# A change to a kernel

A Trainium2 kernel in raw Bass. Each change is traced through the code before it is run; then its result is given, and at the end why.

## The inputs

From the reference program:

~~~python
D_MODEL = 1024
BATCH = 1
SEQ = 512
DEPTH = 4
DEC_BATCH = 8
DEC_SEQ = 1
PAST_LEN = 256
PAGE_SIZE = 128
N_MIXERS = 3
POOL_WINDOWS = (2, 4, 8, 16)
N_POOL_GROUPS = len(POOL_WINDOWS)
POOL_GROUP = D_MODEL // N_POOL_GROUPS
POOL_HIST = max(POOL_WINDOWS) - 1
CONV_WIDTH = 31
CONV_HIST = CONV_WIDTH - 1
N_HEADS = 8
HEAD_DIM = D_MODEL // N_HEADS
QK_DIM = HEAD_DIM // 2
D_FF = -(-8 * D_MODEL // (3 * 256)) * 256
QBLOCK = 128
NORM_EPS = 1e-6
MASK_VALUE = -1e30
N_POOL_LAYERS = len(range(0, DEPTH, N_MIXERS))
N_CONV_LAYERS = len(range(1, DEPTH, N_MIXERS))
N_ATTN_LAYERS = len(range(2, DEPTH, N_MIXERS))
kernel_name = "pool_conv_diffattn_hybrid_step"
~~~

The reference program's inputs, by name, type and shape:

~~~text
x_prompt: float32 [1, 512, 1024]
x_sample: float32 [8, 1, 1024]
state_pool: float32 [2, 8, 15, 1024]
state_conv: float32 [1, 8, 30, 1024]
cache_k: float32 [1, 20, 128, 8, 2, 64]
cache_v: float32 [1, 20, 128, 8, 128]
page_table: int32 [8, 2]
norm_mix: float32 [4, 1024]
norm_ffn: float32 [4, 1024]
pool_w: float32 [2, 4, 256, 256]
pool_scale: float32 [2, 1024]
conv_w_in: float32 [1, 1024, 2048]
conv_b_in: float32 [1, 2048]
conv_dw: float32 [1, 31, 1024]
conv_dw_b: float32 [1, 1024]
conv_ln_g: float32 [1, 1024]
conv_ln_b: float32 [1, 1024]
conv_w_out: float32 [1, 1024, 1024]
conv_b_out: float32 [1, 1024]
attn_w_qkv: float32 [1, 1024, 3072]
attn_q_norm: float32 [1, 64]
attn_k_norm: float32 [1, 64]
attn_lq1: float32 [1, 64]
attn_lk1: float32 [1, 64]
attn_lq2: float32 [1, 64]
attn_lk2: float32 [1, 64]
attn_subln: float32 [1, 128]
attn_w_o: float32 [1, 1024, 1024]
ffn_w_gate: float32 [4, 1024, 2816]
ffn_w_up: float32 [4, 1024, 2816]
ffn_w_down: float32 [4, 2816, 1024]
~~~

## The kernel

This version passes the check below. Parts that the changes do not touch are left out, as marked.

~~~python
import math
from contextlib import ExitStack
import numpy as np
import concourse.bass as bass
from concourse import mybir
F32 = mybir.dt.float32
F32R = mybir.dt.float32r
I32 = mybir.dt.int32
ALU = mybir.AluOpType
ACT = mybir.ActivationFunctionType
AX = mybir.AxisListType
P = 128
D = 1024
KT = D // P
# ... lines 15 to 20 stand in the diff
PAST, PAGE = 256, 128
WINDOWS = (2, 4, 8, 16)
# ... lines 23 to 28 left out
FH = 11
PLAIN = 4
PAIRS_OF = (range(0, FH - PLAIN), range(FH - PLAIN, 2 * FH - PLAIN))
PAIRS = 2 * FH - PLAIN
LOADS, DOWN, DOWN_M = [], [], []
# ... lines 34 to 47 left out
UNIT, TILE = {}, {}
_u = _m = 0
for _name, _units, _tiles in ORDER:
    UNIT[_name], TILE[_name] = _u, _m
    _u, _m = _u + _units, _m + _tiles
UNITS = _u
V_MIX, V_FFN, V_PSCALE, V_BIN, V_DWB, V_LNG, V_LNB, V_BOUT, V_DW, V_QN, V_KN, V_SUB = (
# ... lines 55 to 62 left out
    return 32 * (b % 4) + HEADS * (b // 4) + h
KEY_BANKS = DEC * HEADS // 2
TURN_BANK = (0, 1, 2, 0, 1, 2, 3, 1)
def key_takes(n):
    return n // 3 + 1 if n % 3 == 2 else 2 * (n // 3) + n % 3 + 1
class At:
    def __init__(self, start, step=0, i=None):
        self.start, self.step, self.i = start, step, i
    def __add__(self, k):
        return At(self.start + k, self.step, self.i)
    @property
    def v(self):
        return self.start if self.i is None else self.i * self.step + self.start
    def slot(self, depth):
        assert self.step % depth == 0
        return self.start % depth
    def turn(self, depth):
        assert self.step % depth == 0
        return At(self.start // depth, self.step // depth, self.i)
def raw_of(n):
    off = 0
    for layer in range(4):
# ... lines 85 to 92 left out
def tile_of(t, m):
    if m.i is None:
        return t[:, m.start, :]
    return t[:, bass.ds(m.v, 1), :].rearrange("p o c -> p (o c)")
# ... lines 97 to 135 left out
def trunk_step(nc, x_prompt, x_sample, state_pool, state_conv, cache_k, cache_v, page_table,
# ... lines 137 to 143 left out
    with ctx:
        place = [16512]
        def fixed(name, shape, dt=F32):
            t = nc.alloc_sbuf_tensor_at(name, shape, dt, offset=place[0])
            place[0] += (4 * int(np.prod(shape[1:])) + 31) // 32 * 32
            return t
        def overlay(start):
            at = [start]
            def take(name, shape, dt=F32):
                t = nc.alloc_sbuf_tensor_at(name, shape, dt, offset=at[0])
                at[0] += (4 * int(np.prod(shape[1:])) + 31) // 32 * 32
                take.end = at[0]
                return t
# ... lines 157 to 164 stand in the diff
        sqacc = fixed("sqacc", [P, T])
        sq = fixed("sq", [P, 2, T])
        raw = fixed("raw", [P, 4, 1024])
        w_hi = [fixed(f"w_hi{s}", [P, 1024], F32R) for s in range(2)]
        w_lo = [fixed(f"w_lo{s}", [P, 1024], F32R) for s in range(2)]
        const = fixed("const", [P, N_CONST])
        vec = fixed("vec", [P, 379])
        avg = fixed("avg", [P, P])
# ... lines 173 to 178 left out
        lam_tmp = fixed("lam_tmp", [P, QK + 4])
        stage_at = place[0]
        stage = fixed("stage", [P, D])
        temps_at = place[0]
        take = overlay(temps_at)
        g_buf = take("g_buf", [P, 2, T])
        sg_buf = take("sg_buf", [P, 2, T])
        u_buf = take("u_buf", [P, T])
# ... lines 187 to 195 stand in the diff
        xt = take("xt", [P, 3, 4, HALF])
        xt_hi = take("xt_hi", [P, 3, 4, HALF], F32R)
        block0 = take("block0", [P, 2, 512], F32R)
        xn0_lo = nc.alloc_sbuf_tensor_at("xn0_lo", [P, KT, HALF], F32R, offset=xt_at - 2 * 4 * KT * HALF)
        xt_lo = nc.alloc_sbuf_tensor_at("xt_lo", [P, 3, 4, HALF], F32R, offset=xt_at)
        arena_end = arena_at + 2 * 4 * FT * T
        assert take.end <= arena_end
        early = [nc.alloc_sbuf_tensor_at(f"early{n}", [P, 2, 512], F32R, offset=arena_at + (5 + 2 * n) * 4 * T) for n in range(2)]
        take = overlay(h_lo_at + 5 * 4 * T)
# ... lines 205 to 207 left out
        take = overlay(xin_at)
# ... lines 209 to 213 left out
        take = overlay(stage_at)
        w_sum = take("w_sum", [P, 4, 512])
        begun = [take(f"begun{n}", [P, HALF]) for n in range(3)]
        with_t1 = take("with_t1", [P, HALF])
        silu2 = take("silu2", [P, T])
        gate_n = nc.alloc_sbuf_tensor_at("gate_n", [P, T], F32, offset=stage_at + 4 * 4 * 512)
        up2, h2 = (take(n, [P, T]) for n in ("up2", "h2"))
        up_1 = up2[:, HALF:T]
        assert take.end <= arena_at
        assert arena_end <= nc.sbuf_usable_end
        assert 4 * 4 * D <= arena_at - stage_at
# ... lines 225 to 232 stand in the diff
        gain_rows = take("gain_rows", [P, D])
# ... lines 234 to 252 left out
        take = overlay(mixer_at)
# ... lines 254 to 266 left out
        take = overlay(arena_at)
# ... lines 268 to 274 left out
        act_in = g_buf
        gate_s = sg_buf
        take = overlay(temps_at)
# ... lines 278 to 280 left out
        take = overlay(mixer_at)
# ... lines 282 to 302 left out
        take = overlay(head_at)
# ... lines 304 to 308 left out
        take = overlay(temps_at)
# ... lines 310 to 316 left out
        take = overlay(xin_at)
# ... lines 318 to 321 left out
        take = overlay(arena_at)
# ... lines 323 to 330 left out
        acc = nc.alloc_psum_tensor("acc", [P, 4, 512], F32)
# ... lines 332 to 335 left out
        def sem(name):
            return ctx.enter_context(nc.semaphore(name))
        landed = [sem(f"landed{s}") for s in range(4)]
# ... lines 339 to 345 stand in the diff
        tp_full, tp_taken = sem("tp_full"), sem("tp_taken")
# ... lines 347 to 390 left out
        XS = ((xn0, xn0_hi, xn0_lo, slice(0, 4)), (xn0, xn0_hi, xn0_lo, slice(4, 8)), (xt, xt_hi, xt_lo, 1),
              (xt, xt_hi, xt_lo, 0), (xt, xt_hi, xt_lo, 2))
        XS = [(own[:, k], hi[:, k], lo[:, k]) for own, hi, lo, k in XS]
# ... lines 394 to 412 left out
        def halves(t):
            return t.rearrange("p (h c) -> p h c", h=2)
# ... lines 415 to 421 left out
        def _(sp):
            def into_raw(slot, src, cols):
                sp.dma_start(raw[:, slot, 0:cols].rearrange("p (k c) -> p k c", c=src.shape[-1]), src).then_inc(landed[slot], 16)
# ... lines 425 to 433 left out
            def load_ffn(layer):
# ... lines 435 to 438 left out
                def down_tile(half, d):
                    k0, k1 = ((0, 6), (6, FH))[d % 2]
# ... lines 441 to 469 left out
            def shifted(j):
# ... lines 471 to 474 left out
                for f in range(16 if j < 3 else BY_SP):
                    to, src = shift(j, f)
                    sp.dma_start(to, src).then_inc(glu_in[j % 2], 16)
            table = [[None, None] for b in range(DEC)]
            for i in range(KT):
                for half in range(2):
                    table[i][half] = sp.value_load(page_table[i:i + 1, half:half + 1], min_val=0, max_val=cache_k.shape[1] - 1)
                    load(At(UNIT["conv_in"] + 2 * i + half), tiles(conv_w_in[0], 0, KT, slice(half * D + i * P, half * D + (i + 1) * P)))
                if i == 0:
                    sp.wait_ge(units_done, UNIT["conv_in"])
# ... lines 485 to 493 left out
                load(At(UNIT["conv_out"] + i), tiles(conv_w_out[0], 0, KT, slice(i * P, (i + 1) * P)))
# ... lines 495 to 497 left out
            def page(dst, cache, b, landed_sem):
                for j in range(2):
                    sp.dma_start(dst[:, j, :], cache[0, bass.ds(table[b][j], 1)].rearrange("o p h d -> p (o h d)")).then_inc(landed_sem, 16)
            ck = cache_k.rearrange("l n p h c d -> l n p h (c d)")
            for h in range(HEADS):
                for j in range(3):
                    load(At(UNIT["qkv"] + 3 * h + j), tiles(attn_w_qkv[0], 0, KT, slice(j * D + h * P, j * D + (h + 1) * P)))
                if h == 0:
                    sp.wait_ge(units_done, UNIT["qkv"])
# ... lines 507 to 510 left out
                load(At(UNIT["w_o"] + i), tiles(attn_w_o[0], 0, KT, slice(i * P, (i + 1) * P)))
            sp.wait_ge(units_done, UNIT["w_o"])
# ... lines 513 to 515 left out
            sp.wait_ge(split_lo, UNIT["w_o"] + 2)
# ... lines 517 to 529 left out
                load(At(UNIT["w_o"] + i), tiles(attn_w_o[0], 0, KT, slice(i * P, (i + 1) * P)))
# ... lines 531 to 536 left out
            tb = TP["end"] + 2 * (KT - 1)
# ... lines 538 to 542 left out
            sp.wait_ge(last_stored, 32)
            sp.wait_ge(moved, 48)
# ... lines 545 to 569 stand in the diff
                pe.wait_ge(rstd_ready, r)
                for h in range(2):
                    last = pe.matmul(pair[:, h, 0:HALF], avg[:], sqacc[:, h * HALF:(h + 1) * HALF], start=True, stop=True)
                last.then_inc(mean_ready, 1)
            def first_unit(n, m, r, xi):
                def before(k):
# ... lines 576 to 582 stand in the diff
                if b >= 2:
                    pe.wait_ge(tp_taken, b - 1)
                to = bank[b % 2]
                for cols, src in parts:
                    rows_n, cols_n = src.shape[0], src.shape[-1]
                    last = pe.transpose(to[0:cols_n, cols:cols + rows_n], src, ident[0:rows_n, 0:rows_n])
# ... lines 589 to 602 left out
            def pool(q):
# ... lines 604 to 622 left out
                def group(g):
# ... lines 624 to 626 left out
                    for mt in range(2):
                        m = At(m0 + 2 * g + mt)
                        if m.start >= 2:
                            pe.wait_ge(evacuated, m.start - 1)
                        elif q == 0:
# ... lines 632 to 638 stand in the diff
                    pe.wait_ge(bands_in, 32)
                    pe.wait_ge(evacuated, m0 - 1)
# ... lines 641 to 643 left out
                    turn_tile(2, TILE["ffn2"], KT - 1)
# ... lines 645 to 704 left out
                last.then_inc(tp_full, 1)
            def ffn(layer):
# ... lines 707 to 713 stand in the diff
                    hi, lo = block_w(J - PAIRS * layer, b)
                    _, x_hi, x_lo = XS[b]
                    for k in range(4):
                        cols = slice(k * P, (k + 1) * P)
                        for t, (w, v) in enumerate(((hi, x_hi), (hi, x_lo), (lo, x_hi))):
# ... lines 719 to 721 left out
                def seven_blocks(j, tiles_done):
                    J = PAIRS * layer + j
                    if j >= 2:
                        pe.wait_ge(h_ready, FT * layer + PLAIN + j - 1)
# ... lines 726 to 731 left out
                    pe.wait_ge(evacuated, tiles_done)
# ... lines 733 to 742 left out
                def down(half, i):
                    for c in range(4):
                        d, m = at(u + DOWN[half] + 2 * c, 8, i), at(m0 + DOWN_M[half] + c, 4, i)
# ... lines 746 to 752 stand in the diff
                    for j in PAIRS_OF[half]:
                        seven_blocks(j, m0 + DOWN_M[half])
# ... lines 755 to 762 left out
            def turn_tile(layer, m0, m):
                pe.wait_ge(evacuated, m0 + DOWN_M[1] + m + 1)
# ... lines 765 to 771 left out
            def stacked(j, to):
# ... lines 773 to 776 left out
                for r in range(ROUNDS):
                    rows = P if r < ROUNDS - 1 else 32 * (SHIFTS - 1)
                    for c in range(4):
                        last = pe.matmul(to[32 * c:32 * c + 32, :], diag_z[j % 3][0:rows, r, c, :],
                                         glu_z[j % 2][0:rows, c, SHIFTS * r:SHIFTS * r + SEQ], start=r == 0, stop=r == ROUNDS - 1)
                last.then_inc(tile_stacked, 1)
            def conv_mixer():
                u, m0 = UNIT["conv_in"], TILE["conv_in"]
                for i in range(KT):
                    for half in range(2):
                        n = 2 * i + half
# ... lines 788 to 794 stand in the diff
                        if n == 14:
# ... lines 796 to 842 left out
                pe.wait_ge(evacuated, m0)
                assert u % 2 == 0 and m0 % 2 == 0
                for k in range(KT + 2):
                    for i, t in ((0, k), (1, k - 2)):
                        if 0 <= t < KT:
                            if i == 0:
# ... lines 849 to 866 stand in the diff
                def stats(i):
# ... lines 868 to 925 left out
                def turn_keys(n0, n1):
                    for n in range(n0, n1):
                        b, p = divmod(n, 4)
                        if n == 0:
                            pe.wait_ge(evacuated, TILE["w_o"])
# ... lines 931 to 960 left out
                def step_of(h, j, mid, end):
# ... lines 962 to 964 left out
                    elif h < HEADS:
# ... lines 966 to 972 stand in the diff
                def if_head(g, do, *piece):
                    if 0 <= g < HEADS:
                        do(g, *piece)
                for h in range(HEADS + 2):
# ... lines 977 to 983 left out
                    def end():
# ... lines 985 to 996 left out
                    def end():
# ... lines 998 to 1010 left out
                    def end():
# ... lines 1012 to 1052 left out
                def half_unit(i, h):
                    n, m = At(UNIT["w_o"] + i), At(TILE["w_o"] + i)
                    for k in range(KT):
                        if (i, h, k) == (1, 0, 4):
                            pe.wait_ge(os_scaled, 1)
# ... lines 1058 to 1064 stand in the diff
                for i in range(2):
                    half_unit(i, 0)
                pe.wait_ge(mix_lo_ok, MIX["attn"] + 1 + HEADS)
# ... lines 1068 to 1074 stand in the diff
            batch(0, [(k * DEC, xs_rows[:, k * P:(k + 1) * P]) for k in range(KT)])
# ... lines 1076 to 1078 left out
            for k in range(4):
                start_tile(1 + k, k, acc[:, k, :], 0)
# ... lines 1081 to 1089 left out
        def _(act):
# ... lines 1091 to 1095 left out
            def split(n, cols=1024):
                q = raw_of(n)
                act.wait_ge(landed[q.slot(4)], (q.turn(4).v + 1) * 16)
                if n.start >= 2:
                    act.wait_ge(units_done, (n + -1).v)
                act.activation(w_hi[n.slot(2)][:, 0:cols], raw[:, q.slot(4), 0:cols], ACT.Copy).then_inc(split_hi, 1)
            def squares(r, m, c):
                if r > 1 or m.start >= 2:
                    act.wait_ge(sq_added, m.v + (8 * r - 9))
                act.activation(sq[:, c % 2, :], tile_of(x, m), ACT.Square).then_inc(sq_ready, 1)
            def updated(r, tile0, m, c, gain):
                act.wait_ge(evacuated, (m + (tile0 + 1)).v)
                squares(r, m, c)
                if gain is not None:
                    g = vec[:, gain + m.start:gain + m.start + 1] if m.i is None else vec[:, bass.ds((m + gain).v, 1)]
                    act.activation(tile_of(xin_hi, m), tile_of(x, m), ACT.Copy, scale=g).then_inc(xin_hi_ok, 1)
            def token_scale(r):
                act.wait_ge(mean_ready, r)
                step(act.activation(halves(lnb[:]), pair[:, :, 0:HALF], ACT.Ln, bias=eps[:]))
                act.activation(rstd[:], lnb[:], ACT.Exp, scale=-0.5).then_inc(rstd_ready, 1)
            def take_batch(b, dst, src):
                act.wait_ge(tp_full, b + 1)
                act.activation(dst, src, ACT.Copy).then_inc(tp_taken, 1)
            def pool(q):
# ... lines 1120 to 1130 left out
                def high_next(m):
                    act.wait_ge(evacuated, TILE[f"pool{q}"] + m + 1)
                    g = V_FFN + 24 * q + m
                    act.activation(xin_hi[:, m, :], x[:, m, :], ACT.Copy, scale=vec[:, g:g + 1]).then_inc(xin_hi_ok, 1)
# ... lines 1135 to 1171 left out
                act.activation(mix_hi[:, :, SEQ:T], smp_diff[:], ACT.Copy).then_inc(mix_hi_ok, 1)
# ... lines 1173 to 1200 left out
            def ffn(layer):
# ... lines 1202 to 1210 left out
                def x_high(b):
# ... lines 1212 to 1214 left out
                    own, hi, _ = XS[b]
                    act.activation(hi, own, ACT.Copy).then_inc(xs_hi_ok, 1)
                def high(j, b):
                    q, J = raw_of_pair(layer, j), PAIRS * layer + j
                    if b < 2:
                        act.wait_ge(landed[q.slot(4)], (q.turn(4).v + 1) * 16)
                    elif b == 6:
                        act.wait_ge(landed[(q + 1).slot(4)], ((q + 1).turn(4).v + 1) * 16)
# ... lines 1223 to 1225 left out
                def h_high(f):
                    act.wait_ge(h_ready, FT * layer + f + 1)
                    act.activation(h_hi[:, f % FH, :], h2[:], ACT.Copy).then_inc(h_hi_ok, 1)
# ... lines 1229 to 1350 left out
            def conv_mixer():
# ... lines 1352 to 1395 left out
                for f in range(BY_SP, 16):
                    to, src = shift(3, f)
# ... lines 1398 to 1409 left out
                for k in range(KT):
# ... lines 1411 to 1414 left out
                    act.activation(mix_hi[:, k, :], conv[:, k, :], ACT.Copy).then_inc(mix_hi_ok, 1)
# ... lines 1416 to 1418 left out
            def attention():
                u, m0 = UNIT["qkv"], TILE["qkv"]
                token_scale(4)
                def norm(i, dst):
                    act.wait_ge(nrm_ready, i + 1)
                    act.activation(halves(dst[:]), pair[:, :, 0:HALF], ACT.Ln, bias=eps[:]).then_inc(nrm_ln, 1)
                    act.wait_ge(nrm_ln, i + 1)
                    act.activation(dst[:], dst[:], ACT.Exp, scale=-0.5).then_inc(nrm_exp, 1)
                def square(i, src, m):
                    act.wait_ge(evacuated, m + 1)
# ... lines 1429 to 1451 left out
                def take_head(h):
# ... lines 1453 to 1455 left out
                    act.activation(mix_hi[:, h, 0:SEQ], acc[:, TURN_BANK[h], :], ACT.Copy, scale=sub_gain[:]).then_inc(mix_hi_ok, 1)
                for h in range(HEADS + 2):
# ... lines 1458 to 1461 left out
                    if 1 <= h <= HEADS:
# ... lines 1463 to 1465 left out
                        for j, to in enumerate((k_tok, v_tok)):
                            act.activation(to[:, g % 2], pair[:, j, :].rearrange("p (b c) -> p b c", b=4), ACT.Copy).then_inc(t_taken, 1)
# ... lines 1468 to 1558 left out
        def _(dve):
# ... lines 1560 to 1564 left out
            def split(n, cols=1024):
                dve.wait_ge(split_hi, (n + 1).v)
                if n.start >= 2:
                    dve.wait_ge(units_done, (n + -1).v)
                dve.tensor_tensor(w_lo[n.slot(2)][:, 0:cols], raw[:, raw_of(n).slot(4), 0:cols],
# ... lines 1570 to 1576 stand in the diff
                dve.scalar_tensor_tensor(tile_of(xin_lo, m), tile_of(x, m), g, tile_of(xin_hi, m).bitcast(F32),
                                         ALU.mult, ALU.subtract).then_inc(xin_lo_ok, 1)
            def pool(q):
                u, m0, mix = UNIT[f"pool{q}"], TILE[f"pool{q}"], MIX[f"pool{q}"]
                gain = V_MIX + 24 * q
                band = POOL_IN[q][3]
                def low(m):
                    dve.wait_ge(mix_hi_ok, mix + m + 1 + (m > 1))
                    dve.scalar_tensor_tensor(mix_lo[:, m, 0:SEQ], pair[:, m % 2, :], vec[:, gain + m:gain + m + 1],
                                             mix_hi[:, m, 0:SEQ].bitcast(F32), ALU.mult, ALU.subtract).then_inc(mix_lo_ok, 1)
                def update(m):
                    if m % 4 == 3:
                        dve.wait_ge(units_done, u + m // 4 + 1)
                    else:
                        dve.wait_ge(tile_done, 6 * q + 3 * (m // 4) + m % 4 + 1)
# ... lines 1592 to 1598 stand in the diff
                def state_rows(q):
                    dve.wait_ge(gains_in[q], 32)
                    x_tok, xs_tok, _, _, out = POOL_IN[q]
                    for here, rows, col in ((slice(96, P), x_tok[96:P, 3, :], 3), (slice(0, DEC), xs_tok[:], 4)):
# ... lines 1603 to 1608 left out
                if q == 0:
                    for b in range(2, 4):
                        dve.wait_ge(rows_in[b], 16)
                        dve.tensor_tensor_reduce(out=ss_junk[:, b, :], in0=x_rows[:, b, :], in1=x_rows[:, b, :], scale=1.0, scalar=0.0,
                                                 op0=ALU.mult, op1=ALU.add, accum_out=tok[:, SS + b:SS + b + 1]).then_inc(ss_ready, 1)
# ... lines 1614 to 1623 left out
                if q:
                    dve.wait_ge(tp_taken, TP["end"])
# ... lines 1626 to 1684 left out
            def ffn(layer):
# ... lines 1686 to 1697 left out
                def x_low(b):
# ... lines 1699 to 1701 left out
                    own, hi, lo = XS[b]
                    dve.tensor_tensor(lo, own, hi.bitcast(F32), ALU.subtract).then_inc(xs_lo_ok, 1)
                def w_sum_2(j):
                    q, J = raw_of_pair(layer, j), PAIRS * layer + j
                    gate, up = (raw[:, (q + g).slot(4), :] for g in range(2))
                    for g in range(2):
                        dve.wait_ge(landed[(q + g).slot(4)], ((q + g).turn(4).v + 1) * 16)
                    if J:
                        dve.wait_ge(blk_lo, 7 * J - 2)
                    dve.tensor_tensor(w_sum[:, 0, :], up[:, 0:512], up[:, 512:1024], ALU.add).then_inc(w_summed, 1)
# ... lines 1712 to 1714 left out
                def w_sum_4(j):
# ... lines 1716 to 1719 left out
                    dve.tensor_tensor(w_sum[:, 3, :], raw[:, q.slot(4), 512:1024], w_sum[:, 1, :], ALU.subtract).then_inc(w_summed, 1)
                def low(j, b):
                    dve.wait_ge(blk_hi, 7 * (PAIRS * layer + j) + b + 1)
                    hi, lo = block_w(j, b)
                    dve.tensor_tensor(lo, block_of(b, raw_of_pair(layer, j)), hi.bitcast(F32), ALU.subtract).then_inc(blk_lo, 1)
                def h_low(f):
                    dve.wait_ge(h_hi_ok, FT * layer + f + 1)
                    dve.tensor_tensor(h_lo[:, f % FH, :], h2[:], h_hi[:, f % FH, :].bitcast(F32), ALU.subtract).then_inc(h_lo_ok, 1)
                for c in range(PLAIN):
                    n, f = At(u + 2 * c), FT * layer + c
                    if c + 1 == PLAIN:
                        w_sum_2(0)
                        w_sum_4(0)
# ... lines 1733 to 1739 stand in the diff
                        for b in range(4):
                            low(0, b)
# ... lines 1742 to 1744 left out
                    if c + 2 == PLAIN:
                        x_low(1)
                        x_low(2)
                    if c == 1:
                        dve.wait_ge(x_scaled, layer + 1)
                        dve.wait_ge(stored, 16 * STORED[("pool0", "conv", "attn", "pool1")[layer]])
                        for to, a, b, made in ((xt[:, 0], xn1[:, 0:4], xn0[:, 0:4], 0), (xt[:, 1], xn1[:, 4:8], xt[:, 0], 1),
                                         (xt3[:], xn0[:, 4:8], xt[:, 1], 2), (xt[:, 2], xn1[:, 4:8], xn1[:, 0:4], 0)):
                            if made:
# ... lines 1754 to 1760 stand in the diff
                        for b in (5, 6):
                            x_low(b)
                            low(0, b)
                    dve.wait_ge(sg_ready, f + 1)
                    dve.wait_ge(evacuated, m0 + 2 * c + 2)
                    dve.tensor_tensor(h2[:], up2[:], silu2[:], ALU.mult).then_inc(h_ready, 1)
                    if c + 1 < PLAIN:
# ... lines 1768 to 1779 left out
                def join(j, ahead, last):
                    J, f = PAIRS * layer + j, PLAIN + j
                    gate_0, only_t1, gate_1 = (block_bank(J, b) for b in (1, 3, 5))
                    for b in range(7):
                        dve.wait_ge(blk_done, 7 * J + b + 1)
                        if b == 1:
                            dve.wait_ge(begun_ok, 3 * J + 1)
                            dve.wait_ge(h_ready, FT * layer + f)
                            dve.tensor_tensor(silu2[:, 0:HALF], gate_0, begun[0][:], ALU.add).then_inc(joined, 1)
                        if b == 3:
                            dve.wait_ge(begun_ok, 3 * J + 2)
                            dve.tensor_tensor(with_t1[:], only_t1, begun[1][:], ALU.add).then_inc(joined, 1)
                        if b == 4:
                            dve.wait_ge(begun_ok, 3 * J + 3)
                            dve.tensor_tensor(up_1, only_t1, begun[2][:], ALU.add).then_inc(joined, 1)
                        if b == 5:
                            dve.wait_ge(joined, 4 * J + 2)
                            dve.tensor_tensor(silu2[:, HALF:T], gate_1, with_t1[:], ALU.add).then_inc(joined, 1)
                        if b == 6:
# ... lines 1799 to 1801 left out
                            dve.tensor_tensor(h2[:, 0:HALF], block_bank(J, 6), silu2[:, 0:HALF], ALU.mult).then_inc(h_ready, 1)
# ... lines 1803 to 1812 left out
                def down_first():
                    for c in range(KT):
# ... lines 1815 to 1818 left out
                        else:
                            w_sum_2(j)
                            w_sum_4(j)
# ... lines 1822 to 1828 stand in the diff
                            for b in (5, 6):
                                low(j, b)
                            w_sum_2(j + 1)
                def down(i):
                    for c in range(4):
                        n, m = at(u + DOWN[1] + 2 * c, 8, i), at(c, 4, i)
                        last = i != 0 and c == 3 if layer >= 2 else False
# ... lines 1836 to 1843 stand in the diff
                                dve.wait_ge(sq_ready, 48)
                                dve.wait_ge(sq_added, 47)
                                dve.tensor_tensor(sqacc[:], sqacc[:], sq[:, 1, :], ALU.add).then_inc(sq_added, 1)
# ... lines 1847 to 1868 left out
            def conv_mixer():
# ... lines 1870 to 1879 left out
                def taps(f0, f1):
                    for f in range(f0, f1):
# ... lines 1882 to 1888 left out
                        else:
                            ins = dve.scalar_tensor_tensor(out, glu[:, i, w:w + SEQ], tap, tap_sum, ALU.mult, ALU.add)
# ... lines 1891 to 1894 left out
                for i in range(KT):
                    n = At(u + 2 * i)
# ... lines 1897 to 1908 stand in the diff
                    dve.scalar_tensor_tensor(glu[:, i, HIST_C:HIST_C + T], act_in[:, 0, :], vec[:, V_BIN + i:V_BIN + i + 1],
                                             gate_s[:, i % 2, :], ALU.add, ALU.mult).then_inc(glu_ready, 1)
# ... lines 1911 to 1916 left out
                dve.tensor_tensor(sq[:, 1, 0:SEQ], conv[:, 0, 0:SEQ], conv[:, 1, 0:SEQ], ALU.add).then_inc(conv_summed, 1)
                dve.wait_ge(conv_summed, 1)
                dve.tensor_tensor(sq[:, 1, 0:SEQ], sq[:, 1, 0:SEQ], conv[:, 3, 0:SEQ], ALU.add).then_inc(conv_summed, 1)
# ... lines 1920 to 1925 left out
                dve.tensor_tensor(conv[:, k, SEQ:T], conv[:, k, SEQ:T], sample_bias(k), ALU.add).then_inc(conv_s_ready, 1)
# ... lines 1927 to 1929 left out
                dve.tensor_tensor(conv[:, k, SEQ:T], conv[:, k, SEQ:T], sample_bias(k), ALU.add).then_inc(conv_s_ready, 1)
                dve.wait_ge(conv_s_ready, 2)
                dve.tensor_tensor(sq[:, 1, SEQ:T], conv[:, 0, SEQ:T], conv[:, 1, SEQ:T], ALU.add).then_inc(conv_summed, 1)
                dve.wait_ge(conv_summed, 3)
                dve.tensor_tensor(sq[:, 1, SEQ:T], sq[:, 1, SEQ:T], conv[:, 3, SEQ:T], ALU.add).then_inc(conv_summed, 1)
                dve.wait_ge(cmean, 1)
                for k in range(KT):
                    dve.tensor_tensor(halves(conv[:, k, :]), halves(conv[:, k, :]), acc[:, 0:2, 0:HALF], ALU.subtract).then_inc(cent, 1)
                dve.wait_ge(crstd, 1)
                for j in range(KT + 2):
                    if j < KT:
                        dve.tensor_tensor(glu[:, j, 0:T], conv[:, j, :], sq[:, 0, :], ALU.mult).then_inc(cnorm, 1)
                    if j >= 2:
                        k = j - 2
                        dve.wait_ge(mix_hi_ok, MIX["conv"] + k + 1)
                        dve.tensor_tensor(mix_lo[:, k, :], conv[:, k, :], mix_hi[:, k, :].bitcast(F32), ALU.subtract).then_inc(mix_lo_ok, 1)
# ... lines 1946 to 1953 stand in the diff
                u, m0 = UNIT["qkv"], TILE["qkv"]
                dve.wait_ge(rstd_ready, 5)
                def project(h, j, dst):
                    n = At(u + 3 * h + j)
                    dve.wait_ge(units_done, (n + 1).v)
                    if h:
                        if j < 2:
                            dve.wait_ge(qkn_ready, 2 * h)
# ... lines 1962 to 1968 stand in the diff
                    dve.wait_ge(bias_ready, g + 1)
# ... lines 1970 to 2122 left out
                for t in range(2):
                    here = slice(SEQ + 4 * t, SEQ + 4 * t + 4)
                    ins = dve.scalar_tensor_tensor(mix_lo[:, :, here],
                                                   bank7[:, 0:R].rearrange("p (g u h) -> p u h g", g=4, u=4)[:, t], sub_gain[:],
                                                   mix_hi[:, :, here].bitcast(F32), ALU.mult, ALU.subtract)
                ins.then_inc(mix_lo_ok, 1)
# ... lines 2129 to 2135 stand in the diff
            ffn(0)
            conv_mixer()
            ffn(1)
            attention()
            ffn(2)
            pool(1)
            ffn(3)
        @block.gpsimd
        def _(pool_e):
            def add_squares(r):
                for m in range(KT - (r == 6)):
# ... lines 2147 to 2151 left out
                    else:
                        pool_e.wait_ge(sq_added, 8 * r + m - 8)
                        pool_e.tensor_tensor(sqacc[:], sqacc[:], sq[:, m % 2, :], ALU.add).then_inc(sq_added, 1)
# ... lines 2155 to 2159 left out
            def state_rows(q):
                out = POOL_IN[q][4]
                if q:
                    pool_e.wait_ge(units_done, UNIT["pool1"])
# ... lines 2164 to 2197 left out
            for q in range(2):
# ... lines 2199 to 2211 left out
                for t, i in enumerate(POOL_TILES):
                    out = conv[:, i, 0:SEQ]
                    for w in range(1, TAPS):
# ... lines 2215 to 2225 left out
                        pool_e.tensor_tensor(out, out, prod_p[:, p % 3, :], ALU.add).then_inc(prod_added, 1)
# ... lines 2227 to 2237 left out
                def save(dst, h, src):
                    to = dst[:].rearrange("p (g u h) -> p h u g", g=4, u=4)
                    pool_e.tensor_copy(to[:, h, 0:2, :], src[:, SEQ:T].rearrange("p (u g) -> p u g", u=2)).then_inc(saved_s, 1)
# ... lines 2241 to 2243 left out
                pool_e.wait_ge(units_done, UNIT["qkv"])
                for h in range(HEADS + 1):
                    if h < HEADS:
                        if h >= 2:
                            pool_e.wait_ge(s_taken, 3 * (h - 1))
                        pool_e.tensor_scalar(bias_h[:, h % 2, :], const[:, C_DIST:C_DIST + SEQ], 2.0 ** -(h + 1) / SCALE, 0.0,
                                             ALU.mult, ALU.add).then_inc(bias_ready, 1)
                        pool_e.wait_ge(evacuated, TILE["qkv"] + 3 * h + 3)
# ... lines 2252 to 2315 left out
~~~

## The check

Each version is built for the chip and then run in the instruction-level simulator with its race detector on. The run must end, and the outputs must be finite and agree with the reference within bounds. A version can fail by a data race, a semaphore race, a deadlock, NaN or inf, wrong values, a read of memory that it has not written, or a refusal by the build. The simulator fills memory that was never written with NaN and refuses most reads of bytes that still belong to an earlier tile.

## Change 1, to the kernel above

~~~diff
--- before.py
+++ after.py
@@ -15,6 +15,9 @@
 SEQ, DEC = 512, 8
 T = SEQ + DEC
 HALF = T // 2
+BANK = 512
+FIRST = 282
+REST = T - FIRST
 FF = 2816
 FT = FF // P
 HEADS, QK = 8, 64
@@ -157,8 +160,8 @@
             return take
         x = fixed("x", [P, KT, T])
         xin_at = place[0]
-        xin_hi = fixed("xin_hi", [P, KT, T], F32R)
-        xin_lo = fixed("xin_lo", [P, KT, T], F32R)
+        xin = fixed("xin", [P, 2, KT, T], F32R)
+        xin_hi, xin_lo = xin[:, 0], xin[:, 1]
         rstd_at = place[0]
         rstd = fixed("rstd", [P, T])
         lnb = fixed("lnb", [P, T])
@@ -187,9 +190,9 @@
         h_buf = take("h_buf", [P, 2, T])
         arena_at = take.end
         take = overlay(arena_at)
-        h_hi = take("h_hi", [P, FH, T], F32R)
-        h_lo_at = take.end
-        h_lo = take("h_lo", [P, FH, T], F32R)
+        h_lo_at = arena_at + 4 * FH * T
+        h_both = take("h_both", [P, 2, FH, T], F32R)
+        h_hi, h_lo = h_both[:, 0], h_both[:, 1]
         xn0 = take("xn0", [P, KT, HALF])
         xn0_hi = take("xn0_hi", [P, KT, HALF], F32R)
         xt_at = take.end
@@ -225,8 +228,8 @@
         ident = const[:, C_ID:C_ID + P]
         blk = const[:, C_BLK:C_BLK + P]
         take = overlay(arena_at)
-        mix_hi = take("mix_hi", [P, KT, T], F32R)
-        mix_lo = take("mix_lo", [P, KT, T], F32R)
+        mix_both = take("mix_both", [P, 2, KT, T], F32R)
+        mix_hi, mix_lo = mix_both[:, 0], mix_both[:, 1]
         mixer_at = take.end
         take = overlay(mixer_at)
         band_s = take("band_s", [P, 4, 4, BAND])
@@ -339,7 +342,7 @@
         split_hi, split_lo = sem("split_hi"), sem("split_lo")
         units_done = sem("units_done")
         tile_done = sem("tile_done")
-        evacuated = sem("evacuated")
+        evacuated, folded = sem("evacuated"), sem("folded")
         sq_ready, sq_added = sem("sq_ready"), sem("sq_added")
         mean_ready, rstd_ready = sem("mean_ready"), sem("rstd_ready")
         xin_hi_ok, xin_lo_ok = sem("xin_hi_ok"), sem("xin_lo_ok")
@@ -545,25 +548,37 @@
             sp.wait_ge(stored, 16 * STORED["end"])
         @block.tensor
         def _(pe):
-            def half_products(m, h, w_tile, s, k_hi, k_lo, start, stop):
-                b = 2 * m.slot(2) + h
-                for t, (w, v) in enumerate(((w_hi[s], k_hi), (w_hi[s], k_lo), (w_lo[s], k_hi))):
-                    last = pe.matmul(acc[:, b, 0:HALF], w[:, w_tile * P:(w_tile + 1) * P],
-                                     v[:, h * HALF:(h + 1) * HALF],
-                                     start=start and t == 0, stop=stop and t == 2)
-                return last
-            def tile_products(m, w_tile, s, k_hi, k_lo, start, stop):
-                for h in range(2):
-                    last = half_products(m, h, w_tile, s, k_hi, k_lo, start, stop)
-                return last
-            def unit(n, m, hi, lo, k0=0, k1=KT, kn_=KT, before=None):
+            PARTS = (slice(0, FIRST), slice(FIRST, T))
+            def part_of(h):
+                return acc[:, 0, BANK - FIRST:BANK] if h == 0 else acc[:, 1, 0:REST]
+            def first_part(m, w_tile, s, both, start, stop):
+                to = acc[:, 2 * m.slot(2), BANK - FIRST:BANK]
+                w = slice(w_tile * P, (w_tile + 1) * P)
+                pe.matmul(to, w_hi[s][:, w], both[:, 0, 0:FIRST], start=start, stop=False)
+                pe.matmul(to, w_hi[s][:, w], both[:, 1, 0:FIRST], start=False, stop=False)
+                return pe.matmul(to, w_lo[s][:, w], both[:, 0, 0:FIRST], start=False, stop=stop)
+            def second_part(m, w_tile, s, both, start, stop):
+                to = acc[:, 2 * m.slot(2) + 1, 0:2 * REST]
+                w = slice(w_tile * P, (w_tile + 1) * P)
+                pe.matmul(to.rearrange("p (x c) -> p x c", x=2), w_hi[s][:, w], both[:, :, FIRST:T], start=start, stop=False)
+                return pe.matmul(to[:, 0:REST], w_lo[s][:, w], both[:, 0, FIRST:T], start=False, stop=stop)
+            def second_part_apart(m, w_tile, s, both, start, stop):
+                to = acc[:, 2 * m.slot(2) + 1, 0:REST]
+                w = slice(w_tile * P, (w_tile + 1) * P)
+                pe.matmul(to, w_hi[s][:, w], both[:, 0, FIRST:T], start=start, stop=False)
+                pe.matmul(to, w_hi[s][:, w], both[:, 1, FIRST:T], start=False, stop=False)
+                return pe.matmul(to, w_lo[s][:, w], both[:, 0, FIRST:T], start=False, stop=stop)
+            def tile_products(m, w_tile, s, both, start, stop, second=second_part):
+                first_part(m, w_tile, s, both, start, stop)
+                return second(m, w_tile, s, both, start, stop)
+            def unit(n, m, both, k0=0, k1=KT, kn_=KT, before=None, second=second_part):
                 pe.wait_ge(split_lo, (n + 1).v)
                 if k0 == 0 and (m.i is not None or m.start >= 2):
                     pe.wait_ge(evacuated, (m + -1).v)
                 for k in range(k0, k1):
                     if before is not None:
                         before(k)
-                    last = tile_products(m, k - k0, n.slot(2), hi[:, k, :], lo[:, k, :], k == 0, k == kn_ - 1)
+                    last = tile_products(m, k - k0, n.slot(2), both[:, :, k, :], k == 0, k == kn_ - 1, second)
                 last.then_inc(units_done, 1)
             def means(r):
                 pe.wait_ge(sq_added, 8 * r)
@@ -576,7 +591,7 @@
                     pe.wait_ge(xin_lo_ok, 8 * xi + k + 1)
                     if k == 5 and r not in (1, 7):
                         means(r)
-                unit(n, m, xin_hi, xin_lo, before=before)
+                unit(n, m, xin, before=before, second=second_part_apart)
                 if r in (1, 7):
                     means(r)
             def batch(b, parts, dst=None):
@@ -632,7 +647,7 @@
                             pe.wait_ge(tp_taken, 3 + 2 * mt)
                         for k in range(2):
                             last = tile_products(m, ((g % 2) * 2 + k) * 2 + mt, n.slot(2),
-                                                 mix_hi[:, 2 * g + k, :], mix_lo[:, 2 * g + k, :], k == 0, k == 1)
+                                                 mix_both[:, :, 2 * g + k, :], k == 0, k == 1)
                         last.then_inc(units_done if (g % 2, mt) == (1, 1) else tile_done, 1)
                 if q:
                     pe.wait_ge(hist_in, 64)
@@ -707,7 +722,7 @@
                 u, m0, r = UNIT[f"ffn{layer}"], TILE[f"ffn{layer}"], 2 * layer + 1
                 first_unit(At(u), At(m0), r, XIN[r])
                 for j in range(1, 2 * PLAIN):
-                    unit(At(u + j), At(m0 + j), xin_hi, xin_lo)
+                    unit(At(u + j), At(m0 + j), xin, second=second_part_apart)
                 def block(J, b):
                     pe.wait_ge(blk_lo, 7 * J + b + 1)
                     pe.wait_ge(xs_lo_ok, 7 * layer + b + 1)
@@ -746,7 +761,7 @@
                         for j, (k0, k1) in enumerate(((0, 6), (6, FH))):
                             def before(k):
                                 pe.wait_ge(h_lo_ok, FT * layer + FH * half + k + 1)
-                            unit(d + j, m, h_hi, h_lo, k0, k1, FH, before if c == 0 else None)
+                            unit(d + j, m, h_both, k0, k1, FH, before if c == 0 else None)
                             if half and layer >= 2 and j == 0 and i + c:
                                 turn_tile(layer, m0, 4 * i + c - 1)
                 for half in range(2):
@@ -788,7 +803,7 @@
                         if n == 0:
                             first_unit(At(u), At(m0), 2, XIN[2])
                         else:
-                            unit(At(u + n), At(m0 + n), xin_hi, xin_lo)
+                            unit(At(u + n), At(m0 + n), xin, second=second_part_apart)
                         if n == 12:
                             pe.wait_ge(tp_taken, TP["conv"] + 4)
                             stacked(0, bank6)
@@ -849,18 +864,18 @@
                                 pe.wait_ge(mix_hi_ok, MIX["conv"] + t + 1)
                                 for w in (w_hi, w_lo):
                                     for h in range(2):
-                                        pe.matmul(acc[:, h, 0:HALF], w[0][:, t * P:(t + 1) * P], mix_hi[:, t, h * HALF:(h + 1) * HALF],
+                                        pe.matmul(part_of(h), w[0][:, t * P:(t + 1) * P], mix_hi[:, t, PARTS[h]],
                                                   start=t == 0 and w is w_hi, stop=False)
                                 pe.wait_ge(mix_lo_ok, MIX["conv"] + t + 1)
                                 for h in range(2):
-                                    last = pe.matmul(acc[:, h, 0:HALF], w_hi[0][:, t * P:(t + 1) * P],
-                                                     mix_lo[:, t, h * HALF:(h + 1) * HALF], start=False, stop=t == KT - 1)
+                                    last = pe.matmul(part_of(h), w_hi[0][:, t * P:(t + 1) * P],
+                                                     mix_lo[:, t, PARTS[h]], start=False, stop=t == KT - 1)
                             else:
-                                last = tile_products(At(m0 + i), t, At(u + i).slot(2), mix_hi[:, t, :], mix_lo[:, t, :], t == 0, t == KT - 1)
+                                last = tile_products(At(m0 + i), t, At(u + i).slot(2), mix_both[:, :, t, :], t == 0, t == KT - 1)
                             if t == KT - 1:
                                 last.then_inc(units_done, 1)
                 for i in range(2, KT):
-                    unit(At(u + i), At(m0 + i), mix_hi, mix_lo)
+                    unit(At(u + i), At(m0 + i), mix_both)
             def attention():
                 u, m0 = UNIT["qkv"], TILE["qkv"]
                 pe.wait_ge(consts_in, 16)
@@ -966,7 +981,7 @@
                         def before(k):
                             if k == KT // 2:
                                 mid()
-                        unit(n, m, xin_hi, xin_lo, before=before)
+                        unit(n, m, xin, before=before, second=second_part_apart)
                     else:
                         mid()
                     end()
@@ -1058,7 +1073,7 @@
                             pe.transpose(bank7[:, 0:R], os_tok[:], ident).then_inc(os_back, 1)
                         if (i, h) == (0, 0) and k >= 6:
                             pe.wait_ge(mix_lo_ok, MIX["attn"] + k + 1)
-                        last = half_products(m, h, k, n.slot(2), mix_hi[:, k, :], mix_lo[:, k, :], k == 0, k == KT - 1)
+                        last = (first_part, second_part)[h](m, k, n.slot(2), mix_both[:, :, k, :], k == 0, k == KT - 1)
                     return last
                 pe.wait_ge(split_lo, UNIT["w_o"] + 2)
                 pe.wait_ge(mix_lo_ok, MIX["attn"] + 6)
@@ -1068,7 +1083,7 @@
                 for i in range(2):
                     half_unit(i, 1).then_inc(units_done, 1)
                 for i in range(2, KT):
-                    unit(At(UNIT["w_o"] + i), At(TILE["w_o"] + i), mix_hi, mix_lo)
+                    unit(At(UNIT["w_o"] + i), At(TILE["w_o"] + i), mix_both)
             pe.wait_ge(ready0, 2)
             pe.wait_ge(ident_in, 16)
             pe.wait_ge(rows_in[4], 16)
@@ -1570,7 +1585,12 @@
                                   w_hi[n.slot(2)][:, 0:cols].bitcast(F32), ALU.subtract).then_inc(split_lo, 1)
             def accumulator(m):
                 b = 2 * m.slot(2)
-                return acc[:, b:b + 2, 0:HALF]
+                return acc[:, b:b + 2, :].rearrange("p b c -> p (b c)")[:, BANK - FIRST:BANK - FIRST + T]
+            def extra_of(m):
+                return acc[:, 2 * m.slot(2) + 1, REST:2 * REST]
+            def add_extra(m, to):
+                dve.tensor_tensor(to[:, FIRST:T], extra_of(m), to[:, FIRST:T], ALU.add).then_inc(folded, 1)
+                dve.wait_ge(folded, (m + 1).v)
             def next_low(xi, m, gain):
                 dve.wait_ge(xin_hi_ok, m.v + (8 * xi + 1))
                 g = vec[:, gain + m.start:gain + m.start + 1] if m.i is None else vec[:, bass.ds((m + gain).v, 1)]
@@ -1592,7 +1612,10 @@
                     if q == 0:
                         dve.wait_ge(tp_taken, m + 2 + (m > 3))
                     s = V_PSCALE + 8 * q + m
-                    dve.scalar_tensor_tensor(halves(x[:, m, :]), accumulator(At(m0 + m)), vec[:, s:s + 1], halves(x[:, m, :]),
+                    dve.scalar_tensor_tensor(x[:, m, FIRST:T], extra_of(At(m0 + m)), vec[:, s:s + 1], x[:, m, FIRST:T],
+                                             ALU.mult, ALU.add).then_inc(folded, 1)
+                    dve.wait_ge(folded, m0 + m + 1)
+                    dve.scalar_tensor_tensor(x[:, m, :], accumulator(At(m0 + m)), vec[:, s:s + 1], x[:, m, :],
                                              ALU.mult, ALU.add).then_inc(evacuated, 1)
                     if m == 3:
                         split(At(u + 2))
@@ -1733,7 +1756,7 @@
                     dve.wait_ge(units_done, n.start + 1)
                     if c:
                         dve.wait_ge(sg_ready, f)
-                    dve.tensor_tensor(halves(gate_n[:]), accumulator(At(0)), halves(rstd[:]), ALU.mult).then_inc(evacuated, 1)
+                    dve.tensor_tensor(gate_n[:], accumulator(At(0)), rstd[:], ALU.mult).then_inc(evacuated, 1)
                     if c + 1 < PLAIN:
                         split(n + 2)
                     else:
@@ -1754,7 +1777,7 @@
                                 dve.wait_ge(x_summed, 4 * layer + made)
                             dve.tensor_tensor(to, a, b, ALU.subtract).then_inc(x_summed, 1)
                     dve.wait_ge(units_done, n.start + 2)
-                    dve.tensor_tensor(halves(up2[:]), accumulator(At(1)), halves(rstd[:]), ALU.mult).then_inc(evacuated, 1)
+                    dve.tensor_tensor(up2[:], accumulator(At(1)), rstd[:], ALU.mult).then_inc(evacuated, 1)
                     if c + 1 == PLAIN:
                         low(0, 4)
                         x_low(4)
@@ -1822,7 +1845,8 @@
                             for b in range(5):
                                 low(j, b)
                         dve.wait_ge(units_done, n.start + 2)
-                        dve.tensor_tensor(halves(x[:, c, :]), accumulator(At(c)), halves(x[:, c, :]), ALU.add).then_inc(evacuated, 1)
+                        add_extra(At(m0 + DOWN_M[0] + c), x[:, c, :])
+                        dve.tensor_tensor(x[:, c, :], accumulator(At(c)), x[:, c, :], ALU.add).then_inc(evacuated, 1)
                         if c + 1 < KT:
                             split(n + 3, 640)
                         else:
@@ -1836,8 +1860,9 @@
                         if n.i is not None or n.start + 2 < UNITS:
                             split(n + 2, 1024 if layer < 2 and c == 3 or last else 768)
                         dve.wait_ge(units_done, (n + 2).v)
+                        add_extra(m + (m0 + DOWN_M[1]), tile_of(x, m))
                         out = tile_of(x, m) if layer < 3 else x_out[:, c, :]
-                        dve.tensor_tensor(halves(out), accumulator(At(c)), halves(tile_of(x, m)), ALU.add)\
+                        dve.tensor_tensor(out, accumulator(At(c)), tile_of(x, m), ALU.add)\
                            .then_inc(evacuated, 1)
                         if n.i is not None or n.start + 3 < UNITS:
                             if layer == 2 and n.i is None and m.start == KT - 1:
@@ -1897,12 +1922,12 @@
                     dve.wait_ge(units_done, (n + 1).v)
                     if i:
                         dve.wait_ge(glu_ready, i)
-                    dve.tensor_tensor(halves(act_in[:, 0, :]), accumulator(At(0)), halves(rstd[:]), ALU.mult).then_inc(evacuated, 1)
+                    dve.tensor_tensor(act_in[:, 0, :], accumulator(At(0)), rstd[:], ALU.mult).then_inc(evacuated, 1)
                     split(n + 2)
                     if i >= 2:
                         taps(TAPS_IN_LOOP[i - 1], (TAPS_IN_LOOP[i - 1] + TAPS_IN_LOOP[i]) // 2)
                     dve.wait_ge(units_done, (n + 2).v)
-                    dve.tensor_tensor(halves(act_in[:, 1, :]), accumulator(At(1)), halves(rstd[:]), ALU.mult).then_inc(evacuated, 1)
+                    dve.tensor_tensor(act_in[:, 1, :], accumulator(At(1)), rstd[:], ALU.mult).then_inc(evacuated, 1)
                     split(n + 3)
                     dve.wait_ge(gate_ready, i + 1)
                     dve.wait_ge(evacuated, m0 + 2 * i + 1)
@@ -1946,8 +1971,9 @@
                 u = UNIT["conv_out"]
                 for i in range(KT):
                     dve.wait_ge(units_done, u + i + 1)
-                    dve.scalar_tensor_tensor(halves(x[:, i, :]), accumulator(At(i)), vec[:, V_BOUT + i:V_BOUT + i + 1],
-                                             halves(x[:, i, :]), ALU.add, ALU.add).then_inc(evacuated, 1)
+                    add_extra(At(TILE["conv_out"] + i), x[:, i, :])
+                    dve.scalar_tensor_tensor(x[:, i, :], accumulator(At(i)), vec[:, V_BOUT + i:V_BOUT + i + 1],
+                                             x[:, i, :], ALU.add, ALU.add).then_inc(evacuated, 1)
                     split(At(u + i + 2))
                     next_low(XIN[3], At(i), V_FFN + 8)
             def attention():
@@ -1962,7 +1988,7 @@
                         else:
                             dve.wait_ge(t_ready, h)
                             dve.wait_ge(saved_s, 4 * h)
-                    dve.tensor_tensor(halves(dst[:]), accumulator(At(m0 + 3 * h + j)), halves(rstd[:]), ALU.mult).then_inc(evacuated, 1)
+                    dve.tensor_tensor(dst[:], accumulator(At(m0 + 3 * h + j)), rstd[:], ALU.mult).then_inc(evacuated, 1)
                     split(n + 2)
                 def maxima(g, piece):
                     dve.wait_ge(qk_ready, 3 * g + piece + 1)
@@ -2129,7 +2155,8 @@
                 u = UNIT["w_o"]
                 for i in range(KT):
                     dve.wait_ge(units_done, u + i + 1)
-                    dve.tensor_tensor(halves(x[:, i, :]), accumulator(At(i)), halves(x[:, i, :]), ALU.add).then_inc(evacuated, 1)
+                    add_extra(At(TILE["w_o"] + i), x[:, i, :])
+                    dve.tensor_tensor(x[:, i, :], accumulator(At(i)), x[:, i, :], ALU.add).then_inc(evacuated, 1)
                     split(At(u + i + 2))
                     next_low(XIN[5], At(i), V_FFN + 16)
             pool(0)
~~~

### Trace

**Step 1. The hunks in order.**
- Constants: BANK = 512, FIRST = 282, REST = 520 - 282 = 238.
- `xin` becomes one [P, 2, KT, T] tensor; `xin_hi` and `xin_lo` are views of it.
- `h_both` and `mix_both` do the same for `h_hi`/`h_lo` and `mix_hi`/`mix_lo`; `h_lo_at` becomes `arena_at + 4 * FH * T`.
- A new semaphore `folded`.
- PE: `first_part` writes columns 230..511 of bank 2·slot. `second_part` writes columns 0..475 of the next bank, and `second_part_apart` columns 0..237. `unit` takes `both` and `second`.
- PE callers: `first_unit`, the plain gate/up units, conv_in and qkv use the apart form; pool, down, conv_out and w_o use the default form. conv_out tile 0 uses `part_of`.
- DVE: `accumulator` is a flat 520-column window; `extra_of` and `add_extra` are new, with `folded` increments and waits.
- DVE users: pool `update`, gate, up, `down_first`, `down`, conv_in, conv_out, `project`, w_o.

**Step 2. Layout of the merged tensors.** Is anything displaced? The old `h_hi` took 4·11·520 = 22880 bytes, which is 715·32, so no padding followed it and `h_lo_at` keeps its value. `xin` and `mix_both` each hold halves of 4·8·520 = 16640 = 520·32 bytes. The second halves start where the separate tensors started. Overlays at `xin_at`, `mixer_at` and `h_lo_at + ...` keep their bytes, and SBUF does not grow.

**Step 3. PE operands.** `first_part` streams 282 columns into 230..511, which ends exactly at the bank's end. `second_part` streams `both[:, :, FIRST:T]`, 2·238 = 476 columns, into 0..475. Both fit the 512-column, one-bank limit that the Trainium skill's PSUM page gives. The first matmul has `start`, which clears that bank's bits; the hi·hi product lands in 0..237 and the hi·lo product in 238..475. The `w_lo` product adds onto 0..237. The extra columns have no `stop` on their last matmul, but that page says `last_mm` has no effect on hardware. The sum of `accumulator` and `extra_of` is therefore the full three-product sum for a `second_part` tile.

**Step 4. DVE operands.** The flat window starts at column 230 and runs to 749: 282 in the first bank, 238 in the second. One instruction reads two adjacent banks; the Trainium skill's advanced-details page allows a read of multiple PSUM banks. Each `tensor_tensor` or `scalar_tensor_tensor` has one PSUM tensor, with `x` or `rstd` in SBUF, so the one-PSUM-input rule holds. `halves` is dropped on both sides, and both are 520 long.

**Step 5. Pool 0, by hand.** Does the new read of `x` after its own write have an order? `update` runs `...ALU.mult, ALU.add).then_inc(folded, 1)` and then `dve.wait_ge(folded, m0 + m + 1)`. With `TILE["pool0"]` = 0, m = 0 raises `folded` to 1 and waits for 1. m = 3 raises it to 4 and waits for 4. m = 7 raises it to 8 and waits for 8. Each wait is met by the instruction before it, and the scalar `s` multiplies both pieces, so the result is right. PE's reuse of a slot waits on `evacuated`, which is raised by the second instruction, after the extra columns were read. Pool 0 is sound.

**Step 6. ffn(0), gate and up tiles.** Four trips of `for c in range(PLAIN)` each evacuate two tiles: `dve.tensor_tensor(gate_n[:], accumulator(At(0)), rstd[:], ALU.mult).then_inc(evacuated, 1)` and the same for `up2`. PE made these with `second_part_apart`, so no extra columns exist and no fold is needed. Eight tiles raise `evacuated` from 8 to 16. `folded` stays at 8, because neither instruction increments it.

**Step 7. ffn(0), first down tile.** Does the tile index used in `add_extra` match the fold count? The lines are `add_extra(At(m0 + DOWN_M[0] + c), x[:, c, :])` and, inside, `.then_inc(folded, 1)` followed by `dve.wait_ge(folded, (m + 1).v)`.

The definition of `DOWN_M` is left out, but its meaning is fixed by printed users. PE numbers the plain tiles `At(m0 + j)` for j = 0..7, and `seven_blocks` waits `evacuated` for `m0 + DOWN_M[half]`. `turn_tile` waits `m0 + DOWN_M[1] + m + 1`. These are global tile numbers that count gate and up tiles, so `DOWN_M[0]` is 8 and the first down tile is 8 + 8 + 0 = 16.

For c = 0 the fold raises `folded` from 8 to 9. The wait asks for 17. A `wait_ge` of 17 with the value 9 is unmet.

**Step 8. Can another instruction supply the missing 8?** `folded` is created by this diff, so unprinted, unchanged lines cannot name it. Its only increments are in pool `update` and in `add_extra`, both on the vector engine's queue. Every later increment stands behind this wait in that in-order stream. PE, ACT, GpSimd and SP raise it nowhere. The vector engine therefore waits for increments that only it could issue later. `evacuated` stays at 16, the other engines run out of satisfiable waits, and the run cannot end. The printed code is straight Python at this place, not a conditional path.

**Step 9. Is an earlier failure possible?** The `folded` wait is same-engine, with one producer in order, so no different increments can race for it. The PE bank reuse before this point has the same `evacuated` waits as step 5. The apart units write only columns that `accumulator` reads: 230..511 and 0..237. Nothing printed before the first down tile fails.

**Step 10. Remaining places, briefly.** conv_out tile 0 goes through `part_of(h)`, which sums all three products into columns 0..237 and never writes 238..475. The DVE loop nevertheless calls `add_extra(At(TILE["conv_out"] + i), ...)` at i = 0, which would read whatever bank 1 held there. `cent` shows columns 0..259 of that bank used earlier for the mean, so the addend is stale. This would be a values fault, but it lies after ffn(0). The `add_extra` waits in conv_out, w_o and `down` carry the same count mismatch, larger each time as conv_in and qkv tiles pass without folds.

**Step 11. Weighing.** Two faults stand: the unmet `folded` wait at ffn(0)'s first down tile, on every schedule, and the stale extra of conv_out tile 0, which is never reached. The forecast is a hang: the vector engine stops at `folded` ≥ 17 with the count at 9, and the rest of the kernel stalls behind it.

Verdict before the run: it deadlocks (chance of passing: 2 in 100).

### Result

The version deadlocked.

~~~text
DeadlockException: Deadlock detected!
simulate(): machine quiescent with 42 timeline(s) still parked — deadlock:
  core 0 I-18173: parked on SemWait { wait: SyncWait { sync_type: semaphore, id: 106, ant_name: Some("units_done"), wait_mode: sem_ge_imm, wait_value: Some(14), wait_reg: None }, receive_overhead_ns: 8 }
  core 0 I-22688: parked on SemWait { wait: SyncWait { sync_type: semaphore, id: 109, ant_name: Some("folded"), wait_mode: sem_ge_imm, wait_value: Some(17), wait_reg: None }, receive_overhead_ns: 7 }
  core 0 I-259: parked on SemWait { wait: SyncWait { sync_type: semaphore, id: 105, ant_name: Some("split_lo"), wait_mode: sem_ge_imm, wait_value: Some(14), wait_reg: None }, receive_overhead_ns: 0 }
  core 0 I-28282: parked on SemWait { wait: SyncWait { sync_type: semaphore, id: 110, ant_name: Some("sq_ready"), wait_mode: sem_ge_imm, wait_value: Some(9), wait_reg: None }, receive_overhead_ns: 8 }
  core 0 I-2872: parked on SemWait { wait: SyncWait { sync_type: semaphore, id: 105, ant_name: Some("split_lo"), wait_mode: sem_ge_reg, wait_value: None, wait_reg: Some("PE_tmp_2869") }, receive_overhead_ns: 29 }
[cut]
~~~

## Trying a fix

Step 7 found it: I-22688 is parked on `folded` for 17 while the count stands at 9, since `add_extra` waits by tile number. This repair waits by fold number everywhere, pool 1 included, and skips conv_out tile 0, whose extra columns are stale (step 10).

~~~diff
--- before.py
+++ after.py
@@ -55,4 +55,9 @@
     _u, _m = _u + _units, _m + _tiles
 UNITS = _u
+FOLDS, _f = {}, 0
+for _name, _folds in (("pool0", KT), ("ffn0", 2 * KT), ("conv_out", KT - 1), ("ffn1", 2 * KT),
+                      ("w_o", KT), ("ffn2", 2 * KT), ("pool1", KT), ("ffn3", 2 * KT)):
+    FOLDS[_name] = _f
+    _f += _folds
 V_MIX, V_FFN, V_PSCALE, V_BIN, V_DWB, V_LNG, V_LNB, V_BOUT, V_DW, V_QN, V_KN, V_SUB = (
     0, 32, 64, 80, 96, 104, 112, 120, 128, 376, 377, 378)
@@ -1589,7 +1594,7 @@
             def extra_of(m):
                 return acc[:, 2 * m.slot(2) + 1, REST:2 * REST]
-            def add_extra(m, to):
+            def add_extra(m, before, to):
                 dve.tensor_tensor(to[:, FIRST:T], extra_of(m), to[:, FIRST:T], ALU.add).then_inc(folded, 1)
-                dve.wait_ge(folded, (m + 1).v)
+                dve.wait_ge(folded, (m + (before + 1)).v)
             def next_low(xi, m, gain):
                 dve.wait_ge(xin_hi_ok, m.v + (8 * xi + 1))
@@ -1615,5 +1620,5 @@
                     dve.scalar_tensor_tensor(x[:, m, FIRST:T], extra_of(At(m0 + m)), vec[:, s:s + 1], x[:, m, FIRST:T],
                                              ALU.mult, ALU.add).then_inc(folded, 1)
-                    dve.wait_ge(folded, m0 + m + 1)
+                    dve.wait_ge(folded, FOLDS[f"pool{q}"] + m + 1)
                     dve.scalar_tensor_tensor(x[:, m, :], accumulator(At(m0 + m)), vec[:, s:s + 1], x[:, m, :],
                                              ALU.mult, ALU.add).then_inc(evacuated, 1)
@@ -1846,5 +1851,5 @@
                                 low(j, b)
                         dve.wait_ge(units_done, n.start + 2)
-                        add_extra(At(m0 + DOWN_M[0] + c), x[:, c, :])
+                        add_extra(At(c), FOLDS[f"ffn{layer}"], x[:, c, :])
                         dve.tensor_tensor(x[:, c, :], accumulator(At(c)), x[:, c, :], ALU.add).then_inc(evacuated, 1)
                         if c + 1 < KT:
@@ -1861,5 +1866,5 @@
                             split(n + 2, 1024 if layer < 2 and c == 3 or last else 768)
                         dve.wait_ge(units_done, (n + 2).v)
-                        add_extra(m + (m0 + DOWN_M[1]), tile_of(x, m))
+                        add_extra(m, FOLDS[f"ffn{layer}"] + KT, tile_of(x, m))
                         out = tile_of(x, m) if layer < 3 else x_out[:, c, :]
                         dve.tensor_tensor(out, accumulator(At(c)), tile_of(x, m), ALU.add)\
@@ -1972,5 +1977,6 @@
                 for i in range(KT):
                     dve.wait_ge(units_done, u + i + 1)
-                    add_extra(At(TILE["conv_out"] + i), x[:, i, :])
+                    if i:
+                        add_extra(At(i), FOLDS["conv_out"] - 1, x[:, i, :])
                     dve.scalar_tensor_tensor(x[:, i, :], accumulator(At(i)), vec[:, V_BOUT + i:V_BOUT + i + 1],
                                              x[:, i, :], ALU.add, ALU.add).then_inc(evacuated, 1)
@@ -2156,5 +2162,5 @@
                 for i in range(KT):
                     dve.wait_ge(units_done, u + i + 1)
-                    add_extra(At(TILE["w_o"] + i), x[:, i, :])
+                    add_extra(At(i), FOLDS["w_o"], x[:, i, :])
                     dve.tensor_tensor(x[:, i, :], accumulator(At(i)), x[:, i, :], ALU.add).then_inc(evacuated, 1)
                     split(At(u + i + 2))
~~~

Each wait now asks for the fold just issued: 9 to 24 in `ffn(0)`, 25 to 31 in conv_out, 32 to 47 in `ffn(1)`, then 48 to 55 and on to 95. PSUM slots keep their parity, and conv_out tile 0 takes no stale addend. The new risks are a loop whose trips differ from the two assumed for `down`, and a left-out reader of the old bank columns or another fault behind the hang. Passing is more likely than not. Chance of passing: 77 in 100.

The patched version passed the check.

The run confirms the cure: each fold wait now matches the folds issued, and the kernel ends with good values; the patched version was not run on a chip. No order is added beyond the change's own fold waits, and nothing is given up. That a feed-forward layer folds sixteen tiles rests on the left-out callers of `down`, as the forecast allowed. The skipped fold of conv_out tile 0 was not tested alone.

## Why change 1 failed

The rule comes from the code: a wait must not exceed the increments issued before it when all its producers stand on the waiter's own in-order queue. A count raised for only some tiles cannot be awaited by a number that counts them all.

Before the change one vector instruction evacuated each of these tiles and raised `evacuated`, so the global tile number and that count agreed, and an evacuation, being one instruction, had no earlier write of its own to wait for. A chip would hang too, by the code's own arithmetic (not run).

The trace in hindsight. The forecast was right. Steps 7 and 8 decided it, and both hold. Step 7 inferred `DOWN_M[0]` = 8 and step 5 took `TILE["pool0"]` = 0 from left-out definitions; the printed target agrees with both. Step 10's stale extra at conv_out tile 0 was never reached in the failing run. The patched version skips that fold with `if i:` and leaves the tile out of the counts in `FOLDS`. Step 10 passed over pool 1's wait, which has the same mismatch.

To carry over. When a change adds a semaphore raised for only some tiles, count its increments up to each wait by hand past the first stage that skips it, and do not reuse the global tile number as the target.
